# A change to a kernel

A Trainium2 kernel in Tile for eight cores. Each change is traced through the code before it is run; then its result is given, and at the end why.

## The inputs

From the reference program:

~~~python
D_MODEL = 2048
BATCH = 1
SEQ = 512
DEPTH = 2
CONV_CH = 1024
CONV_GROUPS = 8
CONV_K = 31
MLA_HEADS = 8
QK_NOPE = 128
QK_ROPE = 64
V_HEAD = 128
Q_RANK = 512
KV_RANK = 512
ROPE_BASE = 10000.0
Q_BLOCK = 128
MLA_WIDTH = MLA_HEADS * V_HEAD
HGRN_HEADS = 16
HGRN_EXPAND = 128
HGRN_FDIM = HGRN_HEADS * HGRN_EXPAND
HGRN_HEAD_V = D_MODEL // HGRN_HEADS
HGRN_CHUNK = 64
EPS = 1e-6
N_EVEN = (DEPTH + 1) // 2
N_ODD = DEPTH // 2
EVEN_MIX = CONV_CH + MLA_WIDTH
EVEN_IN = 3 * CONV_CH + Q_RANK + KV_RANK + QK_ROPE + MLA_WIDTH
ODD_IN = 2 * HGRN_FDIM + 2 * D_MODEL
kernel_name = "hybrid_conv_mla_hgrn2_gated"
_drawn_inputs = setup_float32
def setup_float32(seed: int = 0) -> dict:
    key = jax.random.key(0)
    ks = jax.random.split(key, 18)
    def nrm(k, shape, scale):
        return jax.random.normal(k, shape, jnp.float32) * scale
    def gain(k, shape):
        return 1.0 + 0.02 * jax.random.normal(k, shape, jnp.float32)
    return {
        "x": nrm(ks[0], (BATCH, SEQ, D_MODEL), 1.0),
        "ev_norm_g": gain(ks[1], (N_EVEN, D_MODEL)),
        "ev_w_in": nrm(ks[2], (N_EVEN, D_MODEL, EVEN_IN), D_MODEL ** -0.5),
        "conv_w": nrm(ks[3], (N_EVEN, CONV_K, CONV_CH), CONV_K ** -0.5),
        "conv_b": nrm(ks[4], (N_EVEN, CONV_CH), 0.02),
        "conv_ln_g": gain(ks[5], (N_EVEN, CONV_CH)),
        "conv_ln_b": nrm(ks[6], (N_EVEN, CONV_CH), 0.02),
        "mla_q_norm_g": gain(ks[7], (N_EVEN, Q_RANK)),
        "mla_w_uq": nrm(ks[8], (N_EVEN, Q_RANK, MLA_HEADS, QK_NOPE + QK_ROPE), Q_RANK ** -0.5),
        "mla_kv_norm_g": gain(ks[9], (N_EVEN, KV_RANK)),
        "mla_w_ukv": nrm(ks[10], (N_EVEN, KV_RANK, MLA_HEADS, QK_NOPE + V_HEAD), KV_RANK ** -0.5),
        "ev_w_out": nrm(ks[11], (N_EVEN, EVEN_MIX, D_MODEL), EVEN_MIX ** -0.5),
        "od_norm_g": gain(ks[12], (N_ODD, D_MODEL)),
        "od_w_in": nrm(ks[13], (N_ODD, D_MODEL, ODD_IN), D_MODEL ** -0.5),
        "hgrn_lb_logits": nrm(ks[14], (DEPTH, HGRN_FDIM), 0.5),
        "hgrn_norm_g": gain(ks[15], (N_ODD, HGRN_HEAD_V)),
        "od_w_out": nrm(ks[16], (N_ODD, D_MODEL, D_MODEL), D_MODEL ** -0.5),
        "final_norm_g": gain(ks[17], (D_MODEL,)),
    }
def setup_float32(seed=0):
    import zlib
    import numpy as np
    out = dict(_drawn_inputs(seed))
    spreads = {}
    factors = {'ev_norm_g': 4.98,
     'conv_b': 12.136,
     'conv_ln_g': 27.148,
     'conv_ln_b': 27.199,
     'mla_q_norm_g': 8.0,
     'mla_kv_norm_g': 8.0,
     'od_norm_g': 8.511,
     'hgrn_norm_g': 37.979,
     'final_norm_g': 7.983}
    for name, (base, spread) in spreads.items():
        noise = np.random.default_rng([zlib.crc32(name.encode()), seed]).standard_normal(out[name].shape)
        drawn = base * np.exp(spread * noise) if base else spread * noise
        out[name] = __import__('jax').numpy.asarray(drawn.astype(out[name].dtype))
    for name, factor in factors.items():
        out[name] = (out[name] * factor).astype(out[name].dtype)
    return out
def setup_inputs():
    return {k: jnp.asarray(v).astype(jnp.bfloat16) for k, v in setup_float32(0).items()}
~~~

## The kernel

This version passes the check below. Parts that the changes do not touch are left out, as marked.

~~~python
from contextlib import ExitStack
import numpy as np
from concourse import mybir
import concourse.bass as bass
F32 = mybir.dt.float32
BF = mybir.dt.bfloat16
U16 = mybir.dt.uint16
F16 = mybir.dt.float16
ALU = mybir.AluOpType
ACT = mybir.ActivationFunctionType
AX = mybir.AxisListType
R8 = ("core_a", "core_b", "hbm")
GROUP = [list(range(8))]
EPS = 1e-6
# ... lines 15 to 28 left out
def _consts():
    p = np.arange(128)
    ident = np.eye(128, dtype=np.float32)
# ... lines 32 to 52 left out
def kernel(tc, ins, outs):
    nc = tc.nc
    V, S, G, T = nc.vector, nc.scalar, nc.gpsimd, nc.tensor
# ... lines 56 to 63 left out
    W_in = ins["ev_w_in"][0]
    W_od = ins["od_w_in"][0]
    pid = nc.sync.partition_id()
    with tc.sbuf_pool(name="pp", bufs=1) as P, tc.psum_pool(name="ps", bufs=1) as PS, ExitStack() as es:
        es1 = ExitStack()
        P1 = es1.enter_context(tc.sbuf_pool(name="p1", bufs=1))
        K = es1.enter_context(tc.sbuf_pool(name="k1", bufs=2))
        def pmm(name="mm"):
            return PS.tile([128, 512], F32, name=name, tag="mm", bufs=6)
        def ptp(name="tp", dt=BF):
            return PS.tile([128, 1024], dt, name=name, tag="tp", bufs=2)
        mhalf = P.tile([128, 1], F32, name="mhalf")
        G.memset(mhalf[:], -0.5)
        def rpow(ap):
            G.tensor_tensor(ap, ap, mhalf[:].to_broadcast(list(ap.shape)), op=ALU.pow)
        turn = [0]
        def bcast(src, mine, name):
            turn[0] += 1
            with tc.collective(replica_groups=GROUP, shared_outs=[src[:]], sems=1, stream=turn[0]) as cc:
                inc = cc.remote_dma_broadcast_einops(src[:], mine[:], remote_sem=cc.sems[0], repeat="R p f -> S p R f")
                cc.wait_inc(cc.sems[0], inc, acquire=[src[:]])
# ... lines 85 to 88 left out
        ident, neg, dup = (bfc[:, i * 128:(i + 1) * 128] for i in range(3))
# ... lines 90 to 94 left out
        wA = [P1.tile([128, 16, 128], BF, name=f"wA{i}") for i in range(5)]
        def loadA(i, off):
            nc.sync.dma_start(out=wA[i][:], in_=W_in[:, bass.ds(pid * 128 + off, 128)].rearrange("(k p) c -> p k c", p=128))
        nc.sync.dma_start(out=xh[:], in_=x[bass.ds(pid * 64, 64), :].rearrange("t (h c) -> (t h) c", h=2))
        nc.scalar.dma_start(out=dupf[:], in_=f32c_d[:, 512:640])
        nc.scalar.dma_start(out=f16c[:], in_=f16c_d[:])
# ... lines 101 to 108 stand in the diff
            (34, 4, ins["mla_q_norm_g"][:, :].rearrange("o (k c) -> (o k) c", c=128)),
            (38, 4, ins["mla_kv_norm_g"][:, :].rearrange("o (k c) -> (o k) c", c=128)),
            (31, 1, ins["conv_b"][:, :]),
            (32, 1, ins["conv_ln_g"][:, :]),
            (33, 1, ins["conv_ln_b"][:, :]),
# ... lines 114 to 119 stand in the diff
            (2, 4, ins["hgrn_lb_logits"][:, :].rearrange("l (k c) -> (l k) c", c=128)),
            (6, 1, ins["hgrn_norm_g"][:, :]),
        ]
        for n_, (o, n, src) in enumerate(vec_srcb):
            nc.sync.dma_start(out=rowb[o:o + n, :], in_=src)
        loadA(2, 1024)
        wkp = P1.tile([128, 16, 64], BF, name="wkp")
        nc.sync.dma_start(out=wkp[:], in_=W_in[:, 4096:4160].rearrange("(k p) c -> p k c", p=128))
        loadA(4, 2048)
# ... lines 129 to 134 stand in the diff
        pst = pmm("pst")
        T.matmul(pst[:, 0:1], lhsT=dupf[:], rhs=ss0[:, 0:1], start=True, stop=True)
        V.tensor_scalar(ss0[:, 1:2], pst[:, 0:1], 1.0 / 2048, EPS, op0=ALU.mult, op1=ALU.add)
        rpow(ss0[:, 1:2])
# ... lines 139 to 145 left out
        evH = [P1.tile([128, 8, 256], F16, name=f"evH{p}") for p in range(4)]
# ... lines 147 to 154 left out
        with tc.collective(replica_groups=GROUP, shared_outs=[e[:] for e in evH], sems=4, stream="h") as cc:
            incs = [cc.remote_dma_broadcast_einops(evH[p][:], mineH[p][:], remote_sem=cc.sems[p], repeat="R p f -> S p R f") for p in range(4)]
            for p in range(4):
                cc.wait_inc(cc.sems[p], incs[p], acquire=[evH[p][:]])
        KORD = [(p, jj, h) for p in range(4) for jj in range(2) for h in range(2)]
        def kidx(p, jj, h):
            return h * 8 + 2 * p + jj
# ... lines 162 to 179 left out
        def norm_T1(ps, dt, name, mid=None):
            sb = K.tile([128, 512], dt, name=name + "_sb", bufs=1)
            jk = K.tile([128, 128], BF, name=name + "_jk", bufs=1)
# ... lines 183 to 197 left out
        def norm_T2(sb, dgs, name):
            o = pmm(name + "_n")
            for c in range(4):
                T.matmul(o[:, c * 128:(c + 1) * 128], lhsT=sb[:, c * 128:(c + 1) * 128], rhs=dgs[c][:], start=True, stop=True)
            return o
# ... lines 203 to 205 left out
        def get_ss(dst, src):
            V.tensor_reduce(dst, src.rearrange("p r (c b) -> p b r c", c=2), axis=AX.XY, op=ALU.add)
        vps = ptp("vps")
# ... lines 209 to 231 stand in the diff
        sqL = K.tile([128, 512], BF, name="sqL", bufs=1)
        S.activation(sqL[:], ps[:], ACT.Square)
        V.tensor_scalar(mineL[:, 0:512], ps[:], gl[:, 0:1], None, op0=ALU.mult)
        ps_v = gemmA(1)
        pss = pmm("pssL")
# ... lines 237 to 248 stand in the diff
            tap(j)
        put_ss(mineL[:, 576:584], pss[:, 0:4], 4)
        wkr = P1.tile([128, 16, 128], BF, name="wkr")
# ... lines 252 to 254 left out
        ps_g = gemmA(2)
        pk = pmm("pk")
        for n_, (p, jj, h) in enumerate(KORD):
            T.matmul(pk[:, 0:64], lhsT=wkr[:, kidx(p, jj, h), :], rhs=mineH[p][:, (jj * 2 + h) * 64:(jj * 2 + h + 1) * 64], start=(n_ == 0), stop=(n_ == 15))
        vpb = ptp("vpb")
        T.transpose(vpb[:, 0:7], rowb[:], ident[0:7, 0:7])
        tg = K.tile([128, 512], F32, name="tg", bufs=1)
        S.activation(tg[:], ps_g[:], ACT.Tanh, scale=0.5)
# ... lines 263 to 276 stand in the diff
        bcast(evL, mineL, "evL")
# ... lines 278 to 280 left out
        wuq = P1.tile([128, 4, 192], BF, name="wuq")
        nc.sync.dma_start(out=wuq[:], in_=ins["mla_w_uq"][0, :, 0, :].rearrange("(k p) c -> p k c", p=128))
# ... lines 283 to 295 stand in the diff
        wo1 = P.tile([128, 16, 256], BF, name="wo1")
# ... lines 297 to 299 left out
        wB = [P.tile([128, 16, 256], BF, name=f"wB{i}") for i in range(4)]
        def srcB(off):
# ... lines 302 to 327 stand in the diff
                T.matmul(ps[:], lhsT=w(k), rhs=evL[:, slot0 + k, 0:512], start=(k == 0), stop=(k == 3))
            return ps
        kT = P1.tile([128, 512], F16, name="kT")
        V.tensor_tensor(kT[:], projT(lambda k: wukv[:, k, 0:128], 4)[:], rkb[:], op=ALU.mult)
# ... lines 332 to 336 left out
        psv = pmm("psv")
# ... lines 338 to 340 left out
        qT = P1.tile([128, 512], F16, name="qT")
        qpT = P1.tile([128, 512], F16, name="qpT")
        vM = P1.tile([128, 4, 128], F16, name="vM")
        def mid():
# ... lines 345 to 357 stand in the diff
            tok = slice(i * 128, n)
            ps = pmm("ps_s")
            T.matmul(ps[:, 0:n], lhsT=qT[:, tok], rhs=kT[:, 0:n], start=True, stop=False)
# ... lines 361 to 394 stand in the diff
        def pt(i):
            n = (i + 1) * 128
            pe = pe_[i][0]
            tp = ptp("tpP", F16)
            for j in range(i + 1):
                T.transpose(tp[:, j * 128:(j + 1) * 128], pe[:, j * 128:(j + 1) * 128], identh)
# ... lines 401 to 414 left out
        def x1_res(h):
            for m in range(2):
                px[h, m] = pmm(f"ps_x{m}")
                for b in range(2):
                    T.matmul(px[h, m][:, b * 128:(b + 1) * 128], lhsT=xr[:, h * 2 + b, m * 128:(m + 1) * 128], rhs=ident, start=(b == 0), stop=False, skip_group_check=True)
        def x1_mm(h, m, ks):
# ... lines 421 to 428 stand in the diff
        pt(3)
# ... lines 430 to 432 left out
        dum = P.tile([128, 2], F32, name="dum")
        S.activation(dum[:, 0:1], pTs[2][:, 0:1], ACT.Sigmoid)
        man.close()
        es1.close()
        P = es.enter_context(tc.sbuf_pool(name="p2", bufs=1, reuse_waits="tile"))
        K = es.enter_context(tc.sbuf_pool(name="k2", bufs=2, reuse_waits="tile"))
        man.enter_context(tc.manual_schedule(engines={ET.PE, ET.Activation, ET.DVE}))
        x1b = [P.tile([128, 512], BF, name=f"x1b{h}") for h in range(2)]
        m1 = [[P.tile([128, 256 + 4 * m], BF, name=f"m1_{h}{m}") for m in range(2)] for h in range(2)]
        ev1 = [[P.tile([128, 8, 256 + 4 * m], BF, name=f"ev1_{h}{m}") for m in range(2)] for h in range(2)]
        sq1 = [K.tile([128, 512], BF, name="sq1") for h in range(2)]
        def x1_evac(h, m):
            cols = slice(m * 256, (m + 1) * 256)
# ... lines 446 to 451 left out
        def x1_send(h):
# ... lines 453 to 457 left out
            with tc.collective(replica_groups=GROUP, shared_outs=[e[:] for e in ev1[h]], sems=2, stream=f"x{h}") as cc:
                incs = [cc.remote_dma_broadcast_einops(ev1[h][m][:], m1[h][m][:], remote_sem=cc.sems[m], repeat="R p f -> S p R f") for m in range(2)]
                for m in range(2):
                    cc.wait_inc(cc.sems[m], incs[m], acquire=[ev1[h][m][:]])
# ... lines 462 to 479 left out
        def v4(ap, d):
            return ap.rearrange("p (n d) -> p n d", d=d)
        def hv(ap):
            return ap.rearrange("p (a t) -> p a t", a=2)
# ... lines 484 to 496 stand in the diff
        Q256 = P.tile([128, 512], BF, name="Q256")
        st = [dict(), dict()]
        def gemmB(h, sec):
            ps = pmm(f"psB{sec}")
            for m in range(2):
                for hd in range(2):
                    for r in range(8):
                        T.matmul(ps[:, hd * 256:(hd + 1) * 256], lhsT=wB[sec][:, r * 2 + m, hd * 128:(hd + 1) * 128],
                                 rhs=ev1[h][m][:, r, 0:256], start=(m == 0 and hd == 0 and r == 0), stop=(m == 1 and r == 7), skip_group_check=True)
            return ps
        def rb2(h):
            return st[h]["rb"][:].unsqueeze(1).to_broadcast([128, 2, 256])
        def stat(h):
            d = st[h]
            ssx = P.tile([128, 2], F32, name=f"ssx{h}")
            get_ss(ssx[:], ev1[h][1][:, :, 256:260])
            if h == 1:
                paced(wB[2][0:1, 0, 0:1], ssx[0:1, 0:1], wB[2][:], srcB(4096))
                nc.sync.dma_start(out=wB[3][:], in_=srcB(6144))
# ... lines 516 to 551 stand in the diff
            b = v4(buf, 2 * w)
            sl = slice(w, 2 * w) if right else slice(0, w)
            V.tensor_tensor(b[:, :, sl], b[:, :, sl], mul.unsqueeze(2).to_broadcast([128, 512 // (2 * w), w]), op=ALU.mult)
        def total(h, w):
            t = st[h]["tot"]
            tv = t[w // 2][:].rearrange("p (n d) -> p n d", d=2)
            t[w] = K.tile([128, 512 // w], F32, name=f"tot{w}", bufs=2)
            V.tensor_tensor(t[w][:], tv[:, :, 0], tv[:, :, 1], op=ALU.mult)
        def growK(h, w):
            KG = st[h]["KG"]
            tv = st[h]["tot"][w // 2][:].rearrange("p (n d) -> p n d", d=2)
            dbl(KG[:], w // 2, False, tv[:, :, 1])
# ... lines 564 to 570 stand in the diff
            dbl(QF[:], w // 2, True, tv[:, :, 0])
# ... lines 572 to 581 stand in the diff
            for c in range(4):
                T.matmul(ps[:, c * 128:(c + 1) * 128], lhsT=kl[:, c * 128:(c + 1) * 128], rhs=ql[:, c * 128:(c + 1) * 128], start=True, stop=True)
            def take():
                if w <= 16:
                    V.copy_predicated(A4, mk[:, w.bit_length(), :].unsqueeze(1).to_broadcast([128, 4, 128]), p4)
                else:
                    for o in range(0, 128, 2 * w):
                        S.copy(A4[o:o + w, :, o + w:o + 2 * w], p4[o:o + w, :, o + w:o + 2 * w])
            return take
# ... lines 591 to 597 stand in the diff
                ps = pmm("ps_A256")
                for s_ in range(2):
                    T.matmul(ps[:, s_ * 256:(s_ + 1) * 256], lhsT=K256[:, hd * 256 + s_ * 128:hd * 256 + (s_ + 1) * 128], rhs=Q256[:, hd * 256:(hd + 1) * 256], start=True, stop=True)
                S.copy(A256[:, hd, :, :], ps[:].rearrange("p (s t) -> p s t", s=2))
        def sec_i(h):
            ps = pmm("ps_i")
            for b in range(2):
                for m in range(2):
                    for r in range(8):
                        T.matmul(ps[:, b * 256:(b + 1) * 256], lhsT=ev1[h][m][:, r, b * 128:(b + 1) * 128],
                                 rhs=wB[2][:, r * 2 + m, :], start=(m == 0 and r == 0), stop=(m == 1 and r == 7))
            return ps
        def sec_i2(h, ps):
# ... lines 611 to 675 stand in the diff
            S.activation(jf[:], ps[:, 0:256], ACT.Square, accum_out=sf[:])
            V.tensor_tensor(mf[:, 0:256], ps[:, 0:256], gfin[:], op=ALU.mult)
            put_ss(mf[:, 256:258], sf[:], 1)
            ef = P.tile([128, 8, FW], BF, name=f"ef{i}")
            bcast(ef, mf, f"ef{i}")
            efs.append(ef)
        def fin(i):
            ef = efs[i]
            rf = K.tile([128, 2], F32, name="rf")
            get_ss(rf[:, 0:1], ef[:, :, 256:258])
            S.activation(rf[:, 1:2], rf[:, 0:1], ACT.Sqrt, scale=1.0 / 2048, bias=epst[:])
            V.reciprocal(rf[:, 0:1], rf[:, 1:2])
            of = K.tile([128, 8, 256], BF, name="of", bufs=3)
            V.tensor_scalar(of[:], ef[:, :, 0:256], rf[:, 0:1], None, op0=ALU.mult)
            nc.sync.dma_start(out=out[i * 128:(i + 1) * 128, :].rearrange("p (r c) -> p r c", r=8), in_=of[:])
        def takes(ts):
            for t in ts:
                t()
        stat(0)
# ... lines 695 to 697 left out
        pq_ = gemmB(0, 0)
        sec_f2(0)
        total(0, 2)
# ... lines 701 to 796 stand in the diff
~~~

## The check

Each version is built for the chip and then run in the instruction-level simulator with its race detector on. The run must end, and the outputs must be finite and agree with the reference within bounds. A version can fail by a data race, a semaphore race, a deadlock, NaN or inf, wrong values, a read of memory that it has not written, or a refusal by the build. The simulator fills memory that was never written with NaN and refuses most reads of bytes that still belong to an earlier tile. Tile gives a tile its slot at its first write; tiles of one tag take their slots in the order in which the code first writes them, while other ready work may be reordered; a deadlock over slots is found when the kernel is built.

## Change 1, to the kernel above

~~~diff
--- before.py
+++ after.py
@@ -101,8 +101,12 @@
         nc.scalar.dma_start(out=rowg[:], in_=ins["ev_norm_g"][:, :].rearrange("o (k c) -> (o k) c", c=128))
         nc.scalar.dma_start(out=bfc[:], in_=bfc_d[:])
         csx = P1.tile([128, 72], F32, name="csx")
+        def loadA_part(i, off, p0, p1):
+            for h in range(2):
+                nc.sync.dma_start(out=wA[i][:, h * 8 + 2 * p0:h * 8 + 2 * p1, :],
+                                  in_=W_in[bass.ds(h * 1024 + p0 * 256, (p1 - p0) * 256), bass.ds(pid * 128 + off, 128)].rearrange("(k p) c -> p k c", p=128))
         loadA(0, 3072)
-        loadA(1, 0)
+        loadA_part(1, 0, 0, 2)
         nc.sync.dma_start(out=csx[:], in_=f32c_d[:, bass.ds(pid * 72 + 640, 72)])
         vec_src = [
             (0, 31, ins["conv_w"][0]),
@@ -114,6 +118,7 @@
         ]
         for n_, (o, n, src) in enumerate(vec_src):
             nc.sync.dma_start(out=rows[o:o + n, :], in_=src)
+        loadA_part(1, 0, 2, 4)
         rowb = P1.tile([7, 128], BF, name="rowb")
         vec_srcb = [
             (0, 2, ins["od_norm_g"][:, :].rearrange("o (k c) -> (o k) c", c=128)),
@@ -129,6 +134,9 @@
         man = ExitStack()
         ET = mybir.EngineType
         man.enter_context(tc.manual_schedule(engines={ET.PE, ET.Activation, ET.DVE}))
+        kbs = [[P.tile([128, 512], BF, name=f"kbs0{i}") for i in range(7)]]
+        qbs = [[P.tile([128, 512], BF, name=f"qbs0{i}") for i in range(7)]]
+        Adiag = [P.tile([128, 512], BF, name="Adiag0")]
         ss0 = P.tile([128, 4], F32, name="ss0")
         junk = P1.tile([128, 1024], BF, name="junk")
         S.activation(junk[:], xh[:], ACT.Square, accum_out=ss0[:, 0:1])
@@ -209,23 +217,19 @@
         T.transpose(vps[:, 0:42], rows[0:42, :], ident[0:42, 0:42])
         vec = P.tile([128, 64], F32, name="vec")
         V.tensor_copy(vec[:, 0:42], vps[:, 0:42])
+        NT = 21
+        cwh = P.tile([128, 31], F32, name="cwh")
         cw, cb, lng, lnb = vec[:, 0:31], vec[:, 31:32], vec[:, 32:33], vec[:, 33:34]
         g_od, ghn = vec[:, 42:44], vec[:, 48:49]
         gl = P.tile([128, 9], F32, name="gl")
         V.tensor_tensor(gl[:, 1:9], vec[:, 34:42], csx[:, 64:72], op=ALU.mult)
         V.tensor_reduce(gl[:, 0:1], gl[:, 1:9], axis=AX.X, op=ALU.add)
-        def gemmA(i, halves=False):
+        def gemmA(i):
             ps = pmm(f"psA{i}")
-            ps2 = pmm(f"psA{i}b") if halves else ps
-            for q in ((slice(0, 4), slice(4, 8)) if halves else (slice(0, 8),)):
-                if q.start:
-                    T_out = ps2
-                else:
-                    T_out = ps
-                for n_, (p, jj, h) in enumerate(KORD):
-                    T.matmul(T_out[:].rearrange("p (r t) -> p r t", r=8)[:, q, :], lhsT=wA[i][:, kidx(p, jj, h), :],
-                             rhs=evH[p][:, q, (jj * 2 + h) * 64:(jj * 2 + h + 1) * 64], start=(n_ == 0), stop=(n_ == 15))
-            return (ps, ps2) if halves else ps
+            for n_, (p, jj, h) in enumerate(KORD):
+                T.matmul(ps[:].rearrange("p (r t) -> p r t", r=8), lhsT=wA[i][:, kidx(p, jj, h), :],
+                         rhs=evH[p][:, :, (jj * 2 + h) * 64:(jj * 2 + h + 1) * 64], start=(n_ == 0), stop=(n_ == 15))
+            return ps
         LW = 512 + 64 + 8
         mineL = P1.tile([128, LW], F16, name="mineL")
         ps = gemmA(0)
@@ -237,12 +241,13 @@
         for b in range(4):
             T.matmul(pss[:, b:b + 1], lhsT=sqL[:, b * 128:(b + 1) * 128], rhs=onesh[:, 0:1], start=True, stop=True)
         der = P.tile([128, 48], F32, name="der")
-        lng2, lnb2, lbm1 = der[:, 31:32], der[:, 32:33], der[:, 34:36]
+        lng2, lnb2, lbm1, oml = der[:, 31:32], der[:, 32:33], der[:, 34:36], der[:, 42:44]
         V.tensor_scalar(der[:, 31:33], vec[:, 32:34], 0.5, None, op0=ALU.mult)
         V.tensor_scalar(der[:, 40:42], vec[:, 32:34], 0.25, None, op0=ALU.mult)
-        diags = P1.tile([128, 31, 128], BF, name="diags")
+        diags = P1.tile([128, NT, 128], BF, name="diags")
         def tap(j):
             V.tensor_scalar(diags[:, j, :], ident, cw[:, j:j + 1], 0.5, op0=ALU.mult, op1=ALU.mult)
+        V.tensor_scalar(cwh[:], cw, 0.5, None, op0=ALU.mult)
         u = P1.tile([128, 544], F16, name="u")
         V.memset(u[:, 0:32], 0.0)
         for j in range(16):
@@ -263,14 +268,6 @@
         kp0 = P1.tile([128, 64], BF, name="kp0")
         V.tensor_tensor(kp0[:], pk[:, 0:64], csx[:, 0:64], op=ALU.mult)
         V.scalar_tensor_tensor(u[:, 32:544], tg[:], 1.0, ps_v[:], op0=ALU.add, op1=ALU.mult)
-        def silu2(i, name, halves=False):
-            ps = gemmA(i, halves)
-            tz = K.tile([128, 512], F32, name="tz", bufs=2)
-            o = P1.tile([128, 512], F32, name=name)
-            for q, p_ in (((slice(0, 256), ps[0]), (slice(256, 512), ps[1])) if halves else ((slice(0, 512), ps),)):
-                S.activation(tz[:, q], p_[:, q], ACT.Tanh, scale=0.5)
-                V.scalar_tensor_tensor(o[:, q], tz[:, q], 1.0, p_[:, q], op0=ALU.add, op1=ALU.mult)
-            return o
         T.matmul(pss[:, 64:128], lhsT=dup, rhs=kp0[:], start=True, stop=True)
         S.copy(mineL[:, 512:576], pss[:, 64:128])
         evL = P1.tile([128, 8, LW], F16, name="evL")
@@ -283,13 +280,30 @@
         wukv = P1.tile([128, 4, 256], BF, name="wukv")
         nc.sync.dma_start(out=wukv[:], in_=ins["mla_w_ukv"][0, :, 0, :].rearrange("(k p) c -> p k c", p=128))
         nc.sync.dma_start(out=f32c[:], in_=f32c_d[:, 0:512])
-        for j in range(16, 31):
+        for j in range(16, NT):
             tap(j)
+        acc = P1.tile([128, 512], F32, name="acc")
+        def tapD(j):
+            us = u[:, 2 + j:2 + j + 512]
+            if j == NT:
+                V.tensor_scalar(acc[:], us, cwh[:, j:j + 1], None, op0=ALU.mult)
+            else:
+                V.scalar_tensor_tensor(acc[:], us, cwh[:, j:j + 1], acc[:], op0=ALU.mult, op1=ALU.add)
+        tapD(NT)
         V.tensor_copy(vec[:, 42:49], vpb[:, 0:7])
+        tapD(NT + 1)
         V.tensor_tensor(der[:, 36:38], vec[:, 44:46], vec[:, 46:48], op=ALU.subtract)
         S.activation(der[:, 38:40], der[:, 36:38], ACT.Tanh, scale=0.5)
+        tapD(NT + 2)
         V.tensor_scalar(lbm1, der[:, 38:40], 1.0, -0.5, op0=ALU.add, op1=ALU.mult)
-        saz = silu2(4, "saz")
+        V.tensor_scalar(oml, der[:, 38:40], 1.0, 0.5, op0=ALU.add, op1=ALU.mult)
+        tapD(NT + 3)
+        tapD(NT + 4)
+        ps_z = gemmA(4)
+        saz = P1.tile([128, 512], F32, name="saz")
+        tz = K.tile([128, 512], F32, name="tz", bufs=2)
+        S.activation(tz[:], ps_z[:], ACT.Tanh, scale=0.5)
+        V.scalar_tensor_tensor(saz[:], tz[:], 1.0, ps_z[:], op0=ALU.add, op1=ALU.mult)
         paced(wA[3][0:1, 0, 0:1], mineL[0:1, 583:584], wA[3][:], W_in[:, bass.ds(pid * 128 + 4160, 128)].rearrange("(k p) c -> p k c", p=128))
         xr = P.tile([128, 4, 256], BF, name="xr")
         nc.sync.dma_start(out=xr[:], in_=x[:, bass.ds(pid * 256, 256)].rearrange("(b p) c -> p b c", p=128))
@@ -302,26 +316,33 @@
             return W_od[:, bass.ds(pid * 256 + off, 256)].rearrange("(k p) c -> p k c", p=128)
         nc.sync.dma_start(out=wB[1][:], in_=srcB(2048))
         nc.sync.dma_start(out=wB[0][:], in_=srcB(0))
+        tapD(NT + 5)
         wrot = P1.tile([128, 4, 128], BF, name="wrot")
         V.tensor_copy(wrot[:, :, 0:64], wuq[:, :, 128:192])
         V.tensor_copy(wrot[:, :, 64:96], wuq[:, :, 160:192])
         V.tensor_copy(wrot[:, :, 96:128], wuq[:, :, 128:160])
+        tapD(NT + 6)
         ssl = P.tile([128, 2, 4], F32, name="ssl")
         get_ss(ssl[:, 1, :], evL[:, 4:8, 576:584])
         get_ss(ssl[:, 0, :], evL[:, 0:4, 576:584])
+        for j in range(NT + 7, 30):
+            tapD(j)
         rk, dgk = rstd_tok(ssl[:, 1, :], 4, 1.0 / 512, "rk")
+        tapD(30)
         rq = P.tile([128, 4], F32, name="rq")
         G.tensor_scalar(rq[:], ssl[:, 0, :], 192.0 / 512, 192 * EPS, op0=ALU.mult, op1=ALU.add)
         rpow(rq[:])
         kpT = P1.tile([128, 512], F16, name="kpT")
         G.tensor_copy(kpT[:].rearrange("p (r t) -> p r t", r=8), evL[:, :, 512:576])
+        for t_ in kbs[0] + qbs[0] + Adiag:
+            G.memset(t_[:], 0.0)
         ps_y = pmm("ps_y")
-        for j in range(31):
-            if j == 26:
+        for j in range(NT):
+            if j == NT - 3:
                 rkb = rstd_row(dgk, "rk")
-            T.matmul(ps_y[:], lhsT=diags[:, j, :], rhs=u[:, 2 + j:2 + j + 512], start=(j == 0), stop=(j == 30))
+            T.matmul(ps_y[:], lhsT=diags[:, j, :], rhs=u[:, 2 + j:2 + j + 512], start=(j == 0), stop=(j == NT - 1))
         yb = K.tile([128, 512], F16, name="yb", bufs=1)
-        S.activation(yb[:], ps_y[:], ACT.Identity, bias=cb)
+        V.scalar_tensor_tensor(yb[:], ps_y[:], cb, acc[:], op0=ALU.add, op1=ALU.add)
         def projT(w, slot0):
             ps = pmm("pproj")
             for k in range(4):
@@ -345,13 +366,8 @@
             S.copy(qT[:], pq[:])
             V.tensor_tensor(qpT[:], pqp[:], cs, op=ALU.mult)
         ln_sb, ln_dg = norm_T1(ps_c, F16, "ln", mid)
-        yn = norm_T2(ln_sb, ln_dg, "ln")
-        y2 = K.tile([128, 512], F32, name="y2", bufs=1)
-        S.activation(y2[:], yn[:], ACT.Identity, scale=der[:, 40:41], bias=der[:, 41:42])
-        ty = K.tile([128, 512], F32, name="ty", bufs=1)
-        S.activation(ty[:], yn[:], ACT.Tanh, scale=lng2, bias=lnb2)
-        s1 = K.tile([128, 512], F32, name="s1", bufs=1)
-        V.tensor_tensor(s1[:], y2[:], saz[:], op=ALU.mult)
+        for i in range(4):
+            S.activation(vM[:, i, :], psv[:, i * 128:(i + 1) * 128], ACT.Copy, scale=rk[:, i:i + 1])
         pe_, sc_ps = [], []
         for i in range(4):
             n = (i + 1) * 128
@@ -361,34 +377,54 @@
             T.matmul(ps[:, 0:n], lhsT=qpT[:, tok], rhs=kpT[:, 0:n], start=False, stop=False)
             T.matmul(ps[:, i * 128:n], lhsT=ident, rhs=neg, start=False, stop=True)
             sc_ps.append(ps)
-        def softmax(i):
+        yn = norm_T2(ln_sb, ln_dg, "ln")
+        def smax(i):
             n = (i + 1) * 128
-            ps = sc_ps[i]
             mx = K.tile([128, 4], F32, name="mx", bufs=4)
-            V.reduce_max(mx[:, 0:1], ps[:, 0:n], axis=AX.X)
+            V.reduce_max(mx[:, 0:1], sc_ps[i][:, 0:n], axis=AX.X)
             V.tensor_scalar(mx[:, 1:2], mx[:, 0:1], rq[:, i:i + 1], -1.0, op0=ALU.mult, op1=ALU.mult)
-            pe = K.tile([128, 512], F16, name=f"pe{i}", bufs=1)
-            S.activation(pe[:, 0:n], ps[:, 0:n], ACT.Exp, scale=rq[:, i:i + 1], bias=mx[:, 1:2], accum_out=mx[:, 2:3])
-            pe_.append((pe, mx))
-            S.activation(vM[:, i, :], psv[:, i * 128:(i + 1) * 128], ACT.Copy, scale=rk[:, i:i + 1])
-        def softmax2(i):
+            pe_.append((K.tile([128, 512], F16, name=f"pe{i}", bufs=1), mx))
+        def sexp(i):
+            n = (i + 1) * 128
+            pe, mx = pe_[i]
+            S.activation(pe[:, 0:n], sc_ps[i][:, 0:n], ACT.Exp, scale=rq[:, i:i + 1], bias=mx[:, 1:2], accum_out=mx[:, 2:3])
+        def snorm(i):
             n = (i + 1) * 128
             pe, mx = pe_[i]
             V.reciprocal(mx[:, 3:4], mx[:, 2:3])
             V.tensor_scalar(pe[:, 0:n], pe[:, 0:n], mx[:, 3:4], None, op0=ALU.mult)
-        softmax(0)
+        smax(0)
+        sexp(0)
+        smax(1)
+        sexp(1)
+        smax(2)
+        y2 = K.tile([128, 512], F32, name="y2", bufs=1)
+        S.activation(y2[:], yn[:], ACT.Identity, scale=der[:, 40:41], bias=der[:, 41:42])
+        ty = K.tile([128, 512], F32, name="ty", bufs=1)
+        S.activation(ty[:], yn[:], ACT.Tanh, scale=lng2, bias=lnb2)
+        snorm(0)
+        s1 = K.tile([128, 512], F32, name="s1", bufs=1)
+        V.tensor_tensor(s1[:], y2[:], saz[:], op=ALU.mult)
+        smax(3)
+        sexp(2)
         mineA = P1.tile([128, 512], BF, name="mineA")
         V.scalar_tensor_tensor(mineA[:], ty[:], 1.0, s1[:], op0=ALU.add, op1=ALU.mult)
         evA = P.tile([128, 8, 512], BF, name="evA")
         bcast(evA, mineA, "evA")
-        softmax(1)
-        softmax2(0)
-        softmax(2)
-        softmax2(1)
-        softmax(3)
-        softmax2(2)
-        softmax2(3)
-        sbz = silu2(3, "sbz", True)
+        snorm(1)
+        sexp(3)
+        snorm(2)
+        sbz = P1.tile([128, 512], F32, name="sbz")
+        bz_ps = [None, None]
+        def bz_mm(a):
+            bz_ps[a] = pmm(f"ps_bz{a}")
+            for n_, (p, jj, h) in enumerate(KORD):
+                T.matmul(bz_ps[a][:, 0:256].rearrange("p (r t) -> p r t", r=4), lhsT=wA[3][:, kidx(p, jj, h), :],
+                         rhs=evH[p][:, 4 * a:4 * a + 4, (jj * 2 + h) * 64:(jj * 2 + h + 1) * 64], start=(n_ == 0), stop=(n_ == 15))
+        def bz_silu(a):
+            tz = K.tile([128, 512], F32, name="tz", bufs=2)
+            S.activation(tz[:, 0:256], bz_ps[a][:, 0:256], ACT.Tanh, scale=0.5)
+            V.scalar_tensor_tensor(sbz[:, a * 256:(a + 1) * 256], tz[:, 0:256], 1.0, bz_ps[a][:, 0:256], op0=ALU.add, op1=ALU.mult)
         mineB = [P.tile([128, 256], BF, name=f"mineB{h}") for h in range(2)]
         evB = [P.tile([128, 8, 256], BF, name=f"evB{h}") for h in range(2)]
         pTs = []
@@ -421,8 +457,13 @@
             for k in ks:
                 rhs = evA[:, k, h * 256:(h + 1) * 256] if k < 8 else evB[h][:, k - 8, :]
                 T.matmul(px[h, m][:, 0:256], lhsT=wo1[:, k, m * 128:(m + 1) * 128], rhs=rhs, start=False, stop=(k == 15), skip_group_check=True)
+        bz_mm(0)
+        bz_silu(0)
         pt(0)
         pt(1)
+        snorm(3)
+        bz_mm(1)
+        bz_silu(1)
         pv(0)
         pv(1)
         pt(2)
@@ -484,13 +525,9 @@
         wo2 = P.tile([128, 16, 256], BF, name="wo2")
         gfin = P.tile([128, 256], BF, name="gfin")
         vtok = P.tile([128, 4, 256], BF, name="vtok")
-        kbs = [P.tile([128, 512], BF, name=f"kbs{i}") for i in range(7)]
-        qbs = [P.tile([128, 512], BF, name=f"qbs{i}") for i in range(7)]
-        for t_ in kbs + qbs:
-            G.memset(t_[:], 0.0)
-        Adiag = [P.tile([128, 512], BF, name=f"Adiag{h}") for h in range(2)]
-        for h in range(2):
-            G.memset(Adiag[h][:], 0.0)
+        kbs.append([P.tile([128, 512], BF, name=f"kbs1{i}") for i in range(7)])
+        qbs.append([P.tile([128, 512], BF, name=f"qbs1{i}") for i in range(7)])
+        Adiag.append(P.tile([128, 512], BF, name="Adiag1"))
         A128 = [P.tile([128, 256], BF, name=f"A128_{h}") for h in range(2)]
         A256 = P.tile([128, 2, 2, 256], BF, name="A256")
         K256 = P.tile([128, 512], BF, name="K256")
@@ -516,36 +553,37 @@
                 nc.sync.dma_start(out=wo2[:], in_=ins["od_w_out"][0].rearrange("(k p) c -> p k c", p=128))
                 nc.sync.dma_start(out=gfin[:], in_=ins["final_norm_g"][:].partition_broadcast(128))
             d["r"], d["dgs"] = rstd_tok(ssx[:], 2, 1.0 / 2048, f"r1_{h}")
+            d["ep"] = P.tile([128, 2], F32, name=f"ep{h}")
+            G.tensor_scalar(d["ep"][:], ssx[:], EPS / 2048, EPS * EPS, op0=ALU.mult, op1=ALU.add)
         def row(h):
             st[h]["rb"] = rstd_row(st[h]["dgs"], f"r1_{h}")
         def sec_f(h, ps):
             d = st[h]
             xf = K.tile([128, 512], F32, name="xf", bufs=1)
             V.tensor_tensor(hv(xf[:]), hv(ps[:]), rb2(h), op=ALU.mult)
-            sk = K.tile([128, 512], F32, name="sk", bufs=1)
-            S.activation(sk[:], xf[:], ACT.Sigmoid, scale=-1.0)
-            d["sk"] = sk
+            KG = K.tile([128, 512], F32, name="KG", bufs=2)
+            S.activation(KG[:], xf[:], ACT.Sigmoid, scale=-1.0)
+            d["KG"] = KG
         def sec_f2(h):
             d = st[h]
-            KG = K.tile([128, 512], F32, name="KG", bufs=2)
-            for hd in range(2):
-                V.tensor_scalar(KG[:, hd * 256:(hd + 1) * 256], d["sk"][:, hd * 256:(hd + 1) * 256], lbm1[:, hd:hd + 1], None, op0=ALU.mult)
             f1 = K.tile([128, 512], F32, name="f1", bufs=2)
             for hd in range(2):
-                S.activation(f1[:, hd * 256:(hd + 1) * 256], d["sk"][:, hd * 256:(hd + 1) * 256], ACT.Identity, scale=lbm1[:, hd:hd + 1], bias=1.0)
+                S.activation(f1[:, hd * 256:(hd + 1) * 256], d["KG"][:, hd * 256:(hd + 1) * 256], ACT.Identity, scale=lbm1[:, hd:hd + 1], bias=1.0)
             kl0 = K.tile([128, 512], BF, name="kl0", bufs=2)
-            S.copy(kl0[:], KG[:])
-            d.update(KG=KG, kl0=kl0, tot={1: f1})
+            S.copy(kl0[:], d["KG"][:])
+            d.update(kl0=kl0, tot={1: f1})
         def sec_q(h, ps):
             d = st[h]
-            qn = K.tile([128, 512], F32, name="qn", bufs=1)
-            V.scalar_tensor_tensor(hv(qn[:]), hv(ps[:]), -1.0, rb2(h), op0=ALU.mult, op1=ALU.mult)
-            ql0 = K.tile([128, 512], BF, name="ql0", bufs=2)
-            S.copy(ql0[:], qn[:])
             QF = K.tile([128, 512], F32, name="QF", bufs=2)
-            V.tensor_tensor(QF[:], qn[:], d["tot"][1][:], op=ALU.mult)
+            for hd in range(2):
+                cols = slice(hd * 256, (hd + 1) * 256)
+                V.scalar_tensor_tensor(QF[:, cols], ps[:, cols], oml[:, hd:hd + 1], d["tot"][1][:, cols], op0=ALU.mult, op1=ALU.mult)
             ql1 = K.tile([128, 512], BF, name="ql1", bufs=2)
             S.copy(ql1[:], QF[:])
+            ql0 = K.tile([128, 512], BF, name="ql0", bufs=2)
+            for hd in range(2):
+                cols = slice(hd * 256, (hd + 1) * 256)
+                S.activation(ql0[:, cols], ps[:, cols], ACT.Copy, scale=oml[:, hd:hd + 1])
             d["QF"] = QF
             d["ql"] = {0: ql0, 1: ql1}
         def dbl(buf, w, right, mul):
@@ -564,7 +602,7 @@
             if w == 256:
                 S.copy(K256[:], KG[:])
             else:
-                S.copy(v4(kbs[w.bit_length() - 2][:], 2 * w)[:, :, 0:w], v4(KG[:], 2 * w)[:, :, 0:w])
+                S.copy(v4(kbs[h][w.bit_length() - 2][:], 2 * w)[:, :, 0:w], v4(KG[:], 2 * w)[:, :, 0:w])
         def growQ(h, w):
             QF = st[h]["QF"]
             tv = st[h]["tot"][w // 2][:].rearrange("p (n d) -> p n d", d=2)
@@ -572,10 +610,10 @@
             if w == 256:
                 S.copy(Q256[:], QF[:])
             else:
-                S.copy(v4(qbs[w.bit_length() - 2][:], 2 * w)[:, :, w:2 * w], v4(QF[:], 2 * w)[:, :, w:2 * w])
+                S.copy(v4(qbs[h][w.bit_length() - 2][:], 2 * w)[:, :, w:2 * w], v4(QF[:], 2 * w)[:, :, w:2 * w])
         def level(h, w):
-            kl = st[h]["kl0"] if w < 2 else kbs[w.bit_length() - 2]
-            ql = st[h]["ql"][w] if w < 2 else qbs[w.bit_length() - 2]
+            kl = st[h]["kl0"] if w < 2 else kbs[h][w.bit_length() - 2]
+            ql = st[h]["ql"][w] if w < 2 else qbs[h][w.bit_length() - 2]
             A = Adiag[h]
             ps = pmm("ps_A")
             A4, p4 = v4(A[:], 128), v4(ps[:], 128)
@@ -591,7 +629,7 @@
         def level128(h):
             ps = pmm("ps_A128")
             for hd in range(2):
-                T.matmul(ps[:, hd * 128:(hd + 1) * 128], lhsT=kbs[6][:, hd * 256:hd * 256 + 128], rhs=qbs[6][:, hd * 256 + 128:hd * 256 + 256], start=True, stop=True)
+                T.matmul(ps[:, hd * 128:(hd + 1) * 128], lhsT=kbs[h][6][:, hd * 256:hd * 256 + 128], rhs=qbs[h][6][:, hd * 256 + 128:hd * 256 + 256], start=True, stop=True)
             S.copy(A128[h][:], ps[:, 0:256])
         def level256():
             for hd in range(2):
@@ -611,65 +649,76 @@
             r_ = st[h]["r"]
             for b in range(2):
                 S.activation(vtok[:, h * 2 + b, :], ps[:, b * 256:(b + 1) * 256], ACT.Copy, scale=r_[:, b:b + 1])
-        def sec_g(h, ps):
-            xg = K.tile([128, 512], F32, name="xg1", tag="xf", bufs=1)
-            V.tensor_tensor(hv(xg[:]), hv(ps[:]), rb2(h), op=ALU.mult)
-            sg = K.tile([128, 512], F32, name="sg1", tag="sk", bufs=1)
-            S.activation(sg[:], xg[:], ACT.Sigmoid)
-            st[h]["xg"] = (xg, sg)
-        def sec_g2(h):
-            xg, sg = st[h]["xg"]
-            gate = K.tile([128, 512], F32, name="gate", bufs=1)
-            V.scalar_tensor_tensor(gate[:], xg[:], ghn, sg[:], op0=ALU.mult, op1=ALU.mult)
-            st[h]["gate"] = gate
-        def sec_o(h):
-            ps_o = [pmm(f"ps_oh{hd}") for hd in range(2)]
+        def sec_g(h, b):
+            ps = pmm("ps_g")
+            for m in range(2):
+                for r in range(8):
+                    T.matmul(ps[:, 0:256], lhsT=ev1[h][m][:, r, b * 128:(b + 1) * 128], rhs=wB[3][:, r * 2 + m, :],
+                             start=(m == 0 and r == 0), stop=(m == 1 and r == 7))
+            return ps
+        def sec_g2(h, b, ps):
+            r_ = st[h]["r"][:, b:b + 1]
+            sg = K.tile([128, 256], F32, name="sg1", bufs=2)
+            S.activation(sg[:], ps[:, 0:256], ACT.Sigmoid, scale=r_)
+            gate = K.tile([128, 256], F32, name="gate", bufs=4)
+            V.scalar_tensor_tensor(gate[:], ps[:, 0:256], r_, sg[:], op0=ALU.mult, op1=ALU.mult)
+            st[h]["gate", b] = gate
+        def sec_o(h, t):
+            ps = pmm("ps_oh")
             for hd in range(2):
                 vs = slice(hd * 128, (hd + 1) * 128)
-                for t in range(2):
-                    reg = ps_o[hd][:, t * 128:(t + 1) * 128]
-                    terms = []
-                    if h == 1:
-                        for s_ in range(2):
-                            terms.append((A256[:, hd, s_, t * 128:(t + 1) * 128], vtok[:, s_, vs]))
-                    if t == 1:
-                        terms.append((A128[h][:, hd * 128:(hd + 1) * 128], vtok[:, h * 2, vs]))
-                    terms.append((Adiag[h][:, hd * 256 + t * 128:hd * 256 + (t + 1) * 128], vtok[:, h * 2 + t, vs]))
-                    for n_, (l_, r_) in enumerate(terms):
-                        T.matmul(reg, lhsT=l_, rhs=r_, start=(n_ == 0), stop=(n_ == len(terms) - 1))
-            st[h]["on"] = ps_o
-        ev2 = []
-        def sec_o2(h):
-            on = norm_T2(*st[h]["on"], "hn")
-            if h == 1:
-                m2 = [P.tile([128, 256], BF, name=f"m2_1{b}") for b in range(2)]
-                e2 = [P.tile([128, 8, 256], BF, name=f"ev2_1{b}") for b in range(2)]
+                terms = []
+                if h == 1:
+                    for s_ in range(2):
+                        terms.append((A256[:, hd, s_, t * 128:(t + 1) * 128], vtok[:, s_, vs]))
+                if t == 1:
+                    terms.append((A128[h][:, hd * 128:(hd + 1) * 128], vtok[:, h * 2, vs]))
+                terms.append((Adiag[h][:, hd * 256 + t * 128:hd * 256 + (t + 1) * 128], vtok[:, h * 2 + t, vs]))
+                for n_, (l_, r_) in enumerate(terms):
+                    T.matmul(ps[:, vs], lhsT=l_, rhs=r_, start=(n_ == 0), stop=(n_ == len(terms) - 1))
+            so = K.tile([128, 4], F32, name="so", bufs=4)
+            jk = K.tile([128, 128], BF, name="jo", bufs=2)
+            for hd in range(2):
+                S.activation(jk[:], ps[:, hd * 128:(hd + 1) * 128], ACT.Square, accum_out=so[:, hd:hd + 1])
+            G.tensor_scalar(so[:, 2:4], so[:, 0:2], 1.0 / 128, st[h]["ep"][:, t:t + 1], op0=ALU.mult, op1=ALU.add)
+            rpow(so[:, 2:4])
+            st[h]["o", t] = (ps, so)
+        def sec_o2(h, t):
+            ps, so = st[h]["o", t]
+            on = K.tile([128, 256], BF, name="on", bufs=4)
+            for hd in range(2):
+                vs = slice(hd * 128, (hd + 1) * 128)
+                V.scalar_tensor_tensor(on[:, vs], ps[:, vs], so[:, 2 + hd:3 + hd], st[h]["gate", t][:, vs], op0=ALU.mult, op1=ALU.mult)
+            st[h]["on", t] = on
+        m2 = [P.tile([128, 256], BF, name=f"m2_{i}") for i in range(4)]
+        ev2 = [P.tile([128, 8, 256], BF, name=f"ev2_{i}") for i in range(4)]
+        def sec_o3(h, t):
+            on = st[h]["on", t]
+            tp = ptp("tpo")
+            for hd in range(2):
+                T.transpose(tp[:, hd * 128:(hd + 1) * 128], on[:, hd * 128:(hd + 1) * 128], ident)
+            V.tensor_scalar(m2[h * 2 + t][:], tp[:, 0:256], ghn, None, op0=ALU.mult)
+        def send2(h):
+            es_ = ev2[h * 2:h * 2 + 2]
+            with tc.collective(replica_groups=GROUP, shared_outs=[e[:] for e in es_], sems=2, stream=f"e2{h}") as cc:
+                incs = [cc.remote_dma_broadcast_einops(es_[b][:], m2[h * 2 + b][:], remote_sem=cc.sems[b], repeat="R p f -> S p R f") for b in range(2)]
                 for b in range(2):
-                    tok = slice(b * 128, (b + 1) * 128)
-                    V.tensor_tensor(hv(m2[b][:]), hv(on[:])[:, :, tok], hv(st[h]["gate"][:])[:, :, tok], op=ALU.mult)
-                with tc.collective(replica_groups=GROUP, shared_outs=[e[:] for e in e2], sems=2, stream="e2") as cc:
-                    incs = [cc.remote_dma_broadcast_einops(e2[b][:], m2[b][:], remote_sem=cc.sems[b], repeat="R p f -> S p R f") for b in range(2)]
-                    for b in range(2):
-                        cc.wait_inc(cc.sems[b], incs[b], acquire=[e2[b][:]])
-                ev2.extend((e2[b], 0, 128) for b in range(2))
-                return
-            m2 = P.tile([128, 512], BF, name=f"m2_{h}")
-            V.tensor_tensor(m2[:], on[:], st[h]["gate"][:], op=ALU.mult)
-            e2 = P.tile([128, 8, 512], BF, name=f"ev2_{h}")
-            bcast(e2, m2, f"ev2_{h}")
-            ev2.extend((e2, b * 128, 256) for b in range(2))
+                    cc.wait_inc(cc.sems[b], incs[b], acquire=[es_[b][:]])
         FW = 256 + 2
         efs = []
         epst = P.tile([128, 1], F32, name="epst")
         G.memset(epst[:], EPS)
-        def op2(i):
+        f_ps = {}
+        def op2_mm(i):
             h, b = i // 2, i % 2
-            e2, off, step = ev2[i]
-            ps = pmm("ps_f")
+            e2 = ev2[i]
+            f_ps[i] = ps = pmm("ps_f")
             for m in range(2):
                 T.matmul(ps[:, m * 128:(m + 1) * 128], lhsT=x1b[h][:, m * 256 + b * 128:m * 256 + (b + 1) * 128], rhs=ident, start=(m == 0), stop=False, skip_group_check=True)
             for k in range(16):
-                T.matmul(ps[:, 0:256], lhsT=e2[:, k // 2, (k % 2) * step + off:(k % 2) * step + off + 128], rhs=wo2[:, k, :], start=False, stop=(k == 15), skip_group_check=True)
+                T.matmul(ps[:, 0:256], lhsT=e2[:, k // 2, (k % 2) * 128:(k % 2 + 1) * 128], rhs=wo2[:, k, :], start=False, stop=(k == 15), skip_group_check=True)
+        def op2_out(i):
+            ps = f_ps[i]
             mf = P.tile([128, FW], BF, name=f"mf{i}")
             jf = K.tile([128, 256], BF, name="jf")
             sf = K.tile([128, 1], F32, name="sf")
@@ -701,96 +750,111 @@
         growK(0, 2)
         total(0, 4)
         growK(0, 4)
+        stat(1)
+        for t_ in kbs[1] + qbs[1] + Adiag[1:]:
+            G.memset(t_[:], 0.0)
         total(0, 8)
         growK(0, 8)
-        stat(1)
-        total(0, 16)
-        growK(0, 16)
         sec_q(0, pq_)
         pf = gemmB(1, 1)
         row(1)
+        total(0, 16)
+        growK(0, 16)
+        growQ(0, 2)
         total(0, 32)
         growK(0, 32)
-        growQ(0, 2)
+        growQ(0, 4)
         total(0, 64)
         growK(0, 64)
-        growQ(0, 4)
+        growQ(0, 8)
+        total(0, 128)
+        growQ(0, 16)
         sec_f(1, pf)
-        total(0, 128)
         growK(0, 128)
-        growQ(0, 8)
-        growQ(0, 16)
+        growQ(0, 32)
+        growQ(0, 64)
+        sec_f2(1)
+        growQ(0, 128)
         pq_ = gemmB(1, 0)
-        ta = [level(0, w) for w in (0, 1, 2, 4)]
-        growQ(0, 32)
-        ta[0]()
-        sec_f2(1)
-        growQ(0, 64)
-        ta[1]()
-        growQ(0, 128)
+        ta = [level(0, w) for w in (0, 1)]
         total(1, 2)
         growK(1, 2)
+        ta[0]()
         total(1, 4)
+        growK(1, 4)
+        ta[1]()
+        pi = sec_i(0)
+        sec_q(1, pq_)
+        total(1, 8)
+        growK(1, 8)
+        ta = [level(0, w) for w in (2, 4, 8)]
+        growQ(1, 2)
+        ta[0]()
+        total(1, 16)
+        growK(1, 16)
+        growQ(1, 4)
+        ta[1]()
+        sec_i2(0, pi)
         ta[2]()
-        sec_q(1, pq_)
-        ta[3]()
-        pi = sec_i(0)
-        growQ(1, 2)
-        growK(1, 4)
-        total(1, 8)
-        ta = [level(0, w) for w in (8, 16)]
-        growQ(1, 4)
-        takes(ta)
-        ta = [level(0, w) for w in (32, 64)]
-        sec_i2(0, pi)
+        ta = [level(0, w) for w in (16, 32, 64)]
         takes(ta)
         level128(0)
-        growK(1, 8)
+        pg = sec_g(0, 0)
+        sec_g2(0, 0, pg)
+        sec_o(0, 0)
+        pg = sec_g(0, 1)
+        sec_o(0, 1)
         growQ(1, 8)
-        total(1, 16)
-        growK(0, 256)
-        pg = gemmB(0, 3)
-        sec_o(0)
-        growK(1, 16)
         growQ(1, 16)
         total(1, 32)
         growK(1, 32)
+        sec_g2(0, 1, pg)
+        sec_o2(0, 0)
+        sec_o2(0, 1)
         growQ(1, 32)
+        pi = sec_i(1)
         total(1, 64)
         growK(1, 64)
         growQ(1, 64)
+        ta = [level(1, w) for w in (0, 1)]
+        sec_o3(0, 0)
+        sec_o3(0, 1)
+        send2(0)
+        takes(ta)
         total(1, 128)
-        sec_g(0, pg)
-        def mid():
-            growK(1, 128)
-            sec_g2(0)
-            growQ(1, 128)
-        pi = sec_i(1)
-        st[0]["on"] = norm_T1(st[0]["on"], BF, "hn", mid)
+        growK(1, 128)
+        growQ(1, 128)
+        sec_i2(1, pi)
+        ta = [level(1, w) for w in (2, 4)]
+        growK(0, 256)
         growQ(1, 256)
-        sec_o2(0)
-        ta = [level(1, w) for w in (0, 1, 2, 4)]
-        sec_i2(1, pi)
         takes(ta)
-        ta = [level(1, w) for w in (32, 64)]
+        ta = [level(1, w) for w in (8, 16, 32, 64)]
         takes(ta)
+        level256()
         level128(1)
-        level256()
-        ta = [level(1, w) for w in (8, 16)]
-        takes(ta)
-        sec_o(1)
-        pg = gemmB(1, 3)
-        st[1]["on"] = norm_T1(st[1]["on"], BF, "hn")
-        sec_g(1, pg)
-        sec_g2(1)
-        S.activation(dum[:, 1:2], st[1]["gate"][:, 0:1], ACT.Sqrt, scale=0.0, bias=epst[:])
-        sec_o2(1)
-        op2(0)
-        op2(1)
+        pg0 = sec_g(1, 0)
+        sec_g2(1, 0, pg0)
+        sec_o(1, 0)
+        sec_o(1, 1)
+        pg1 = sec_g(1, 1)
+        sec_o2(1, 0)
+        sec_g2(1, 1, pg1)
+        sec_o3(1, 0)
+        sec_o2(1, 1)
+        S.activation(dum[:, 1:2], st[1]["gate", 1][:, 0:1], ACT.Sqrt, scale=0.0, bias=epst[:])
+        op2_mm(0)
+        sec_o3(1, 1)
+        send2(1)
+        op2_out(0)
+        op2_mm(1)
+        op2_out(1)
+        op2_mm(2)
         fin(0)
-        op2(2)
+        op2_out(2)
+        op2_mm(3)
         fin(1)
-        op2(3)
+        op2_out(3)
         fin(2)
         fin(3)
         man.close()
~~~

### Trace

**Step 1. Hunks in order.**
1. `wA[1]` is loaded by `loadA_part` in four DMAs.
2. `kbs[0]`, `qbs[0]` and `Adiag[0]` move to pool `pp`, with memsets issued later on GpSimd.
3. `NT = 21` and `cwh` are added; `gemmA` loses `halves`.
4. `oml = der[:, 42:44]` is added; `diags` shrinks to 21 taps; `silu2` is removed.
5. Taps 21..30 go to VectorE through `acc`, and `yb` is formed there from `ps_y`.
6. Softmax is split into `smax`, `sexp`, `snorm`; `vM`, `yn` and `y2` move; `bz_mm` and `bz_silu` are new. Tag `mm` is touched.
7. Layer 2 gets per-half `kbs` and `qbs`, plus `ep`; `KG` becomes the sigmoid; `QF` and `ql0` are read from PSUM with `oml`.
8. `sec_g`, `sec_o`, `sec_o2`, `sec_o3` and `send2` are token-major; `op2` is split; the schedule is reordered under `manual_schedule` for PE, ACT and DVE.

**Step 2. Is `wA[1]` fully written?** Part (0,2) writes k 0:4 from rows 0..511 for h=0, and k 8:12 from rows 1024..1535 for h=1. Part (2,4) writes k 4:8 from rows 512..1023 and k 12:16 from rows 1536..2047. All 16 chunks are written once, each from row k·128.

**Step 3. Convolution.** PE covers j=0..20, and `tap` writes 0..15 and 16..20. `tapD` is called for 21, 22, 23, 24, 25, 26, 27, then `range(28, 30)`, then 30, so all 31 taps are covered. The last slice is `u[:, 32:544]`, inside the tile. `acc` is first written at `j == NT`. `yb = (ps_y + cb) + acc` has one PSUM input. `rkb` is still formed at j=18, before `kT` reads it.

**Step 4. Can tag `mm` (6 slots) cycle in attention?** `psv` is now read by four `vM` copies before the scores, so it frees earlier. `sc_ps[0..3]` and `yn` need 5 slots, one already free and four taken from `psv`, `pq`, `pqp` and `ps_c`. Their readers stand earlier in the code. `bz_ps[0]` makes six. `bz_silu(0)` follows at once. `tz` (bufs=2) has three uses, each read before the next. The bodies of `pv` and part of `pt` are left out.

**Step 5. Algebra of q and k.**
- Old product: k·q = (sk·lbm1)·(−q·rb) = sk·q·rb·oml, since `oml = (t+1)·0.5 = −lbm1`.
- New product: `KG = sk`, `QF = ps·oml·f1`, `ql0 = ps·oml`. It lacks only rb, a factor per query token.
- That factor scales a whole output row: o = r·o′, with r² = 1/(ssx/2048+EPS). So o/√(mean o² + EPS) = o′/√(mean o′² + EPS/r²), and EPS/r² = EPS·ssx/2048 + EPS². This matches `ep` as written: `ssx·EPS/2048 + EPS*EPS`.
- In `sec_o`, lhsT is A[s, t], so output partitions are tokens of block t, and `ep[:, t]` fits.
- The unnormalised q is held in bf16 and fp32, so range is not a concern.

**Step 6. Gate and send layout.** `sec_g` gives [token, 256 channels], and `gate = (ps·r)·sigmoid(r·ps)`. `ghn` now multiplies after the transpose, where partitions are the value channel. `m2[i]` is [v, hd·128+token]. `op2_mm` reads `e2[:, k//2, (k%2)·128:...]`, that is core k//2, head k%2, against `wo2[:, k]`. The transposes write 128 bf16 each at even offsets, which keeps whole words as the Trainium skill page "PSUM — Partial Sum Buffer" requires. In `sec_o` the hd=0 group finishes before the `start=True` of hd=1 clears the bank's bits, and that clear leaves the data in place.

**Step 7. Who writes before first reads?**
- `ep[h]` is written in `stat(h)`.
- The `kbs[1]`, `qbs[1]` and `Adiag1` memsets stand before `growK(1, 2)`.
- `total(1,16)` precedes `growK(1,32)`, and `total(1,128)` precedes `growQ(1,256)`; `growK(0,256)` uses `tot128` of half 0 (bufs=2, two tiles).
- `level(0,8)` needs `growK(0,8)` and `growQ(0,8)`, both earlier.
- `gate[0,1]` is written before `sec_o2(0,1)`, and `gate[1,1]` before `sec_o2(1,1)`.
- `wB[3]` is loaded in `stat(1)`, before `sec_g(0,0)`.
- `send2(1)` precedes `op2_mm(2)`.
- `der[:, 42:44]` overlaps no other range of `der`.

**Step 8. Slot count for `mm` in layer 2.** A cycle needs six tiles whose readers stand later in program order.
- At `level(0,0..1)`: `pq_` of half 1 plus two level tiles, 3 live.
- At `sec_i(0)`: `pq_` and `pi`.
- At levels (2,4,8): `pi` plus three, 4 live.
- At `sec_o(0,1)`: o00, `pg` and o01, 3 live; `sec_g2` and `sec_o2` free them.
- At `sec_i(1)` with levels (0,1): 3 live.
- At levels (8,16,32,64): 4 live.
- At o10, o11, `pg1`: 3 live.
- `ps_f` is consumed before the next-but-one tile.

The peak is 4 of 6. For SBUF tags, `so`, `gate` and `on` have 4 slots for 4 uses. `sg1` and `jo` are read at once or not at all. `KG`, `QF`, `ql0`, `ql1`, `kl0` and `f1` have two tiles for two slots. `xf` (bufs=1) is released by its sigmoid. Tag `tp` has `tpo` read immediately.

**Step 9. Operand legality.** The new GpSimd instructions touch SBUF only (`ssx`, `so`, `ep`). `G.tensor_scalar(so[:, 2:4], so[:, 0:2], 1/128, ep[:, t:t+1])` mixes an immediate with an fp32 [128,1] pointer; no earlier GpSimd line uses a pointer scalar, and the Trainium skill does not say it is refused. Each `scalar_tensor_tensor` has at most one PSUM tensor input. `ACT.Copy` with a pointer scale writes bf16 to SBUF, which is a legal destination. `rpow` follows on the same partitions and is ordered by tile tracking. ScalarE and VectorE reading one `ps` bank in `sec_q` and `sec_g2` are serialised per bank by the framework.

**Step 10. Space, per partition.** In phase 1, `pp` grows by 15 KiB and `acc` by 2 KiB; `diags` shrinks by 2.5 KiB. That is about +14.5 KiB.

The printed phase-1 tiles, in KiB:
- `wA` 20, `evH` 16, `mineH` about 2, `evL` 9.1, `wkp` and `wkr` 6, `diags` 5.25.
- `wB` 32, `wo1` 8, `evA` 8, `evB` 8, `kbs`/`qbs`/`Adiag` 15.
- K tiles about 25, others about 30.

The sum is near 185 against about 208 usable, with some tiles left out.

In phase 2 the extra set adds 14 KiB, while `sk`, `qn` and the norm buffers go. `pp` is about 80, `p2` about 85 and `k2` about 30, near 195. The left-out lines prevent an exact total.

**Step 11. Collectives.** `send2` uses separate streams `e20` and `e21` with two semaphores each. Each `ev2` tile is acquired by `wait_inc` before use. `ev2` lives in `p2`, as did the tiles it replaces, and the pool carries `reuse_waits="tile"`. `send2(0)` runs after exchanges `x0` and `x1`, which every core reaches only once its phase-1 results are done.

**Step 12. Weighing.** No printed line gives a certain fault: indices, algebra, first writes and slot counts all close. The riskiest new access is the unnormalised q path, closed by the `ep` line. The next is the remote write into `ev2`, closed by `cc.wait_inc(..., acquire=[es_[b][:]])`. The open possibilities are an SBUF overflow from the extra 15 KiB and a refusal of the GpSimd pointer scalar, ahead of a slot cycle in left-out code. The forecast is a pass.

Verdict before the run: it passes the check (chance of passing: 66 in 100).

### Result

The version was refused by the build.

~~~text
ValueError: Not enough space for pool "k2" with 48.75 kb per partition, max_allocated=0 in MemoryType.SB. There was 36.0625 kb per partition left
Pool allocated at kernel.py:558
~~~

## Trying a fix

The message says pool "k2" wants 48.75 KiB per partition where 36.0625 remain, 12.6875 short. Its printed tags come to 47.75: of 12; KG, f1, QF and gate 4 each; the totals 4; sq1, xf, kl0, ql0, ql1, sg1 and on 2 each; jf 1, jo 0.5, so, sf and rf 0.25. The other 1 is likely in left-out lines. The change set it off chiefly by holding kbs and qbs per half: with Adiag, 15 KiB in "pp" and 15 in "p2", against 16 before. Step 10 put k2 near 30. A repair must free 12.6875 KiB and keep both sets. By fin, wB[0] and wB[1] are dead, and their four 4 KiB halves hold the outputs: minus 12. Tags gate and on need two slots, not four: minus 3.

~~~diff
--- before.py
+++ after.py
@@ -661,5 +661,5 @@
             sg = K.tile([128, 256], F32, name="sg1", bufs=2)
             S.activation(sg[:], ps[:, 0:256], ACT.Sigmoid, scale=r_)
-            gate = K.tile([128, 256], F32, name="gate", bufs=4)
+            gate = K.tile([128, 256], F32, name="gate", bufs=2)
             V.scalar_tensor_tensor(gate[:], ps[:, 0:256], r_, sg[:], op0=ALU.mult, op1=ALU.mult)
             st[h]["gate", b] = gate
@@ -686,5 +686,5 @@
         def sec_o2(h, t):
             ps, so = st[h]["o", t]
-            on = K.tile([128, 256], BF, name="on", bufs=4)
+            on = K.tile([128, 256], BF, name="on", bufs=2)
             for hd in range(2):
                 vs = slice(hd * 128, (hd + 1) * 128)
@@ -735,7 +735,7 @@
             S.activation(rf[:, 1:2], rf[:, 0:1], ACT.Sqrt, scale=1.0 / 2048, bias=epst[:])
             V.reciprocal(rf[:, 0:1], rf[:, 1:2])
-            of = K.tile([128, 8, 256], BF, name="of", bufs=3)
-            V.tensor_scalar(of[:], ef[:, :, 0:256], rf[:, 0:1], None, op0=ALU.mult)
-            nc.sync.dma_start(out=out[i * 128:(i + 1) * 128, :].rearrange("p (r c) -> p r c", r=8), in_=of[:])
+            of = wB[i // 2][:, (i % 2) * 8:(i % 2 + 1) * 8, :]
+            V.tensor_scalar(of, ef[:, :, 0:256], rf[:, 0:1], None, op0=ALU.mult)
+            nc.sync.dma_start(out=out[i * 128:(i + 1) * 128, :].rearrange("p (r c) -> p r c", r=8), in_=of)
         def takes(ts):
             for t in ts:
~~~

Pool "k2" falls to 33.75 KiB, 2.3125 below the space left, and no pool grows. The last gemmB reads of wB[0] and wB[1] stand well before fin(0), and each fin takes its own half. Both gates and both on tiles of half 0 are read before half 1 writes its own, so two slots cannot cycle. The remaining risk is a fault that the build refusal hid, such as the GpSimd pointer scalar or a deadlock in left-out code. Chance of passing: 77 in 100.

The patched version passed the check.

The run confirms that the freed space lets the build place "k2" and that the GpSimd pointer scalar and the new uses of `wB` pass the check; it was not run on a chip. The patch cures the fault and keeps both sets of buffers. With `of` moved, cutting `gate` or `on` alone would free enough; no run tested either cut by itself. That 1 KiB lies in left-out lines is a guess.

## Why change 1 failed

A pool must fit beside every pool that is live with it, as the message shows for `k2` beside `pp` and `p2`. Before the change one set of `kbs` and `qbs` stood in `p2` and served both halves, beside an `Adiag` per half, and that left room for `of` with `bufs=3`. On printed lines `k2` does not shrink to pay for the second set: it loses `sk`, `qn`, the old `gate` and the `hn` norm buffers, 7.25 KiB, and gains `sg1`, the new `gate`, `on`, `jo` and `so`, about 8.6 KiB.

On a chip. The build refuses this version, so no program exists and nothing reaches a chip.

The trace in hindsight. Step 10 went wrong: "`pp` is about 80, `p2` about 85 and `k2` about 30, near 195." The figure for `k2` was not summed from the printed `K.tile` lines, and "`sk`, `qn` and the norm buffers go" credits tiles without counting those that replace them.

With the step's own 80 and 85, the 48.75 of the message makes the total near 214, over the roughly 208 usable that the Trainium skill page "SBUF — State Buffer" gives. The 80 and 85 were also low together: with 36.0625 KiB left of roughly 208, `pp` and `p2` hold about 172, not 165.

Step 12 listed overflow only as open and forecast a pass. Its second suspicion, the GpSimd pointer scalar, stands unchanged in the patched version and is no fault there.

To carry over. When a change duplicates buffers or moves them into a pool that stays open across phases, add up each pool that is live in the later phase tag by tag, bytes per partition of the tag's largest tile times `bufs`. Count the replacement tiles as well as the removed ones before comparing with the SBUF budget.
